# A change to a kernel

A Trainium2 kernel in raw Bass for eight cores. Each change is traced through the code before it is run; then its result is given, and at the end why.

## The inputs

From the reference program:

~~~python
D_MODEL = 1024
BATCH = 1
SEQ = 128
DEPTH = 2
DEC_BATCH = 1
DEC_SEQ = 512
PAST_LEN = 256
GRID_W = 64
HEAD_DIM = 64
RET_HEADS = 4
RWKV_HEADS = 8
MLSTM_HEADS = 4
RET_W = RET_HEADS * HEAD_DIM
RWKV_W = RWKV_HEADS * HEAD_DIM
MLSTM_W = MLSTM_HEADS * HEAD_DIM
MIX_W = RET_W + RWKV_W + MLSTM_W
RWKV_DECAY_RANK = 64
RWKV_A_RANK = 64
RWKV_GATE_RANK = 128
MLSTM_GATES = 2 * 2 * MLSTM_HEADS
RET_IN = 4 * RET_W
RWKV_IN = 3 * RWKV_W + RWKV_DECAY_RANK + RWKV_A_RANK + RWKV_GATE_RANK
MLSTM_IN = 4 * MLSTM_W + MLSTM_GATES
IN_COLS = RET_IN + RWKV_IN + MLSTM_IN
CHUNK = 128
ROPE_BASE = 10000.0
PEER_HEADS = 8
PEER_NKEYS = 128
PEER_EXPERTS = PEER_NKEYS * PEER_NKEYS
PEER_QDIM = 256
PEER_HALF = PEER_QDIM // 2
PEER_TOPK = 16
PEER_BLOCK = 128
DEEPNORM_ALPHA = (2 * DEPTH) ** 0.25
DEEPNORM_BETA = (8 * DEPTH) ** -0.25
LN_EPS = 1e-5
kernel_name = 'hybrid_ret_rwkv7_mlstm_peer_dit_step'
~~~

The reference program's inputs, by name, type and shape, before any split over the cores:

~~~text
x_prompt: float32 [1, 128, 1024]
x_sample: float32 [1, 512, 1024]
c: float32 [1, 1024]
state_ret: float32 [1, 2, 2, 4, 64, 64]
state_rwkv: float32 [1, 2, 2, 8, 64, 64]
state_mlstm_c: float32 [1, 2, 2, 4, 64, 64]
state_mlstm_n: float32 [1, 2, 2, 4, 64]
state_mlstm_m: float32 [1, 2, 2, 4]
c_ctx: float32 [1024]
w_mod: float32 [2, 1024, 6144]
b_mod: float32 [2, 6144]
w_in: float32 [2, 1024, 3856]
w_out: float32 [2, 1024, 1024]
ret_decay: float32 [2, 2, 4]
ret_gn: float32 [2, 2, 256]
rwkv_mu: float32 [2, 1792]
rwkv_w0: float32 [2, 2, 512]
rwkv_w_up: float32 [2, 2, 64, 512]
rwkv_a0: float32 [2, 2, 512]
rwkv_a_up: float32 [2, 2, 64, 512]
rwkv_g_up: float32 [2, 128, 512]
rwkv_kk: float32 [2, 512]
rwkv_ka: float32 [2, 512]
rwkv_rk: float32 [2, 512]
rwkv_gn: float32 [2, 2, 512]
mlstm_conv: float32 [2, 3, 512]
mlstm_gate_bias: float32 [2, 2, 2, 4]
mlstm_gn: float32 [2, 2, 256]
ln1: float32 [2, 2, 1024]
ln2: float32 [2, 2, 1024]
peer_wq: float32 [2, 1024, 2048]
peer_keys: float32 [2, 8, 2, 128, 128]
peer_u: float32 [2, 16384, 1024]
peer_v: float32 [2, 16384, 1024]
~~~

## The kernel

This version passes the check below. Parts that the changes do not touch are left out, as marked.

~~~python
from contextlib import ExitStack
import concourse.bass as bass
from concourse import mybir
P = 128
D_MODEL = 1024
KC = D_MODEL // P
NT = 4
TOK = NT * P
CORES = 8
LAT_CORES = 6
PRE_CORES = CORES - LAT_CORES
OWN_TILES = NT // 2
# ... lines 13 to 16 left out
OWN = 88
DEPTH = 2
HD = 64
CT_RW = 14
CT = CT_RW + 4
COLS = 1 + TOK + 1
IN = TOK
EXPERTS = P * P
TM = 1552
ML_V, ML_O, GATES = 1024, 1280, 1536
TOKEN_PARTS = ((ML_O, 272, 16), (0, 256, 0), (256, 256, 256), (512, 256, 256), (768, 256, 0), (ML_V, 256, 256))
GATE_PART = 0
OWN_CHANNELS = (0, 1, 2, 3, 13, 14, 15)
OWN_COLS = OWN_TILES * P + 16
# ... lines 31 to 58 left out
    def __init__(self, eng, sem, before=0):
        self.eng, self.sem, self.before, self.n = eng, sem, before, 0
    def inc(self, ins):
        self.n += 1
        ins.then_inc(self.sem, 1)
    def sync(self):
        self.eng.wait_ge(self.sem, self.before + self.n)
# ... lines 66 to 68 left out
class Phase:
    def __init__(self, nc, sems):
        self.nc, self.names, self.ctx = nc, sems.split(), ExitStack()
    def __enter__(self):
        self.s = {n: self.ctx.enter_context(self.nc.semaphore(f"{n}_{self.nc.next_id()}")) for n in self.names}
        return self
    def __exit__(self, *a):
        self.ctx.close()
    def sem(self, n):
        return self.s[n]
    def sb(self, name, shape, dt=F32):
        return tile(self.nc, self.ctx, name, shape, dt)
    def meet(self):
        nums = [h.num for h in self.s.values()]
        self.nc.gpsimd.sem_clear(range(min(nums), max(nums) + 1))
        self.nc.all_engine_barrier()
def bc(ap, axis, n):
    v = ap.unsqueeze(axis)
    shape = list(v.shape)
    shape[axis] = n
    return v.to_broadcast(shape)
def tile_cols(t):
    return t * P + 1
def load_all(nc, loads):
    with Phase(nc, "loaded") as ph:
        with nc.Block() as block:
            @block.sync
            def _(sp):
                for to, given in loads:
                    sp.dma_start(to, given).then_inc(ph.sem("loaded"), 16)
                sp.wait_ge(ph.sem("loaded"), 16 * len(loads))
        ph.meet()
def build(nc, D):
    with ExitStack() as ctx:
        def sb(name, shape, dt=F32):
            return tile(nc, ctx, name, shape, dt)
        PS = ctx.enter_context(nc.psum_tensor("PS", [P, 8, 512], F32))
        ident = sb("ident", [P, P])
        ones = sb("ones", [P, P])
        modT = sb("modT", [P, 32])
        scond = sb("scond", [P, KC, 1])
        gcol = sb("gcol", [P, 2, KC])
        keep = sb("keep", [P, NT, 2])
        edge = sb("edge", [P, 1])
# ... lines 113 to 115 left out
        row_loaded = [ctx.enter_context(nc.semaphore(f"row{b}_loaded")) for b in range(BUFS_DENSE + BUFS_OWN)]
# ... lines 117 to 119 left out
        for layer in range(DEPTH):
            last = layer == DEPTH - 1
            src = X if layer else D["x"]
            with ExitStack() as mixer:
                def mb(name, shape, dt=F32):
                    return tile(nc, mixer, name, shape, dt)
                B = {"chan": mb("chan", [P, CT, COLS]),
# ... lines 127 to 169 left out
MOD_W = 2 * D_MODEL
def load_mod(sp, S, D, layer, wm, parts):
    for n in range(KC * len(parts)):
        part, kc = parts[n // KC], n % KC
        if n >= 3:
            sp.wait_ge(S("w_used"), n - 2)
        sp.dma_start(wm[:, n % 3, :], D["w_mod"][layer][kc * P:(kc + 1) * P, part * MOD_W:(part + 1) * MOD_W]).then_inc(S(f"w{n % 3}_loaded"), 16)
def mod_rows(pe, S, PS, scond, ones, bmod, wm, n, bank):
    pe.wait_ge(S(f"w{n % 3}_loaded"), 16 * (n // 3 + 1))
    for c in range(4):
        mm = pe.matmul(PS[0:1, bank + c, :], scond[:, n % KC, :], wm[:, n % 3, c * 512:(c + 1) * 512], start=(n % KC == 0), stop=False)
# ... lines 181 to 189 left out
def load_columns(sp, S, D, layer, M):
    sp.dma_start(M["bmod"][:], D["b_mod"][layer][0:1, 0:MOD_W]).then_inc(S("bias_loaded"), 16)
    load_mod(sp, S, D, layer, M["wm"], (0,))
def make_columns(pe, S, PS, scond, ident, ones, M):
# ... lines 194 to 198 left out
        mm = pe.transpose(PS[:, 4, j:j + 1], M["mrow"][:, j * P:(j + 1) * P], ident[0:1, 0:1])
    mm.then_inc(S("cols_ready"), 1)
def turn_rows(dve, S, PS, modT, M):
    dve.wait_ge(S("rows_ready"), 1)
    dve.tensor_copy(M["mrow"][:], PS[0:1, 0:4, :].rearrange("p b n -> p (b n)")).then_inc(S("rows_kept"), 1)
    keep_columns(dve, S, PS[:, 4, 0:16], modT, 0)
def keep_columns(dve, S, cols, modT, first):
    dve.wait_ge(S("cols_ready"), 1)
    dve.tensor_copy(modT[:, first:first + 16], cols).then_inc(S("mod_ready"), 1)
    dve.wait_ge(S("mod_ready"), 1)
    scale = modT[:, first + 8:first + 16]
    dve.tensor_scalar(scale, scale, 1.0, None, ALU.add).then_inc(S("mod_ready"), 1)
    dve.wait_ge(S("mod_ready"), 2)
def normalise(nc, X, hT, modT, first, PS, ident, nt, hi=None, lo=None, columns=None):
    with Phase(nc, "x_loaded stats_ready var_ready root_ready inv_ready norm_ready turned cols_act cols_dve hi_ready lo_ready " + ("cond_loaded silu_ready " + MOD_COLUMNS if columns else "")) as ph:
        S = ph.sem
        x = ph.sb("nx", [P, nt, D_MODEL])
        xn = ph.sb("nxn", [P, 2, D_MODEL])
        if columns:
            D, scond, ones = columns
# ... lines 219 to 222 left out
        def cols(t):
            return slice(t * P, (t + 1) * P)
        def turned(t, k):
# ... lines 226 to 229 left out
        with nc.Block() as block:
# ... lines 231 to 238 left out
            def _(dve):
# ... lines 240 to 248 left out
                dve.wait_ge(S("root_ready"), 1)
                dve.reciprocal(rs[:, 1, :], rs[:, 0, :]).then_inc(S("inv_ready"), 1)
                dve.wait_ge(S("inv_ready"), 1)
                def norm(t):
                    if t >= 2:
                        dve.wait_ge(S("turned"), t - 1)
                    dve.tensor_scalar(xn[:, t % 2, :], x[:, t, :], mv[:, t, 0:1], rs[:, 1, t:t + 1], ALU.subtract, ALU.mult).then_inc(S("norm_ready"), 1)
                def low_half(t):
                    dve.wait_ge(S("hi_ready"), t + 1)
                    c = cols(t)
                    dve.tensor_tensor(lo[:, :, c], hT[:, :, c], hi[:, :, c].bitcast(F32), ALU.subtract).then_inc(S("lo_ready"), 1)
                for t in range(min(2, nt)):
                    norm(t)
                if columns:
                    turn_rows(dve, S, PS, modT, M)
                for t in range(nt):
                    dve.wait_ge(S("turned"), t + 1)
                    for k in range(HALF_K, KC):
                        dve.tensor_scalar(hT[:, k, cols(t)], turned(t, k), modT[:, first + 8 + k:first + 9 + k], modT[:, first + k:first + k + 1],
                                          ALU.mult, ALU.add).then_inc(S("cols_dve"), 1)
                    if t + 2 < nt:
                        norm(t + 2)
                    if hi is not None and t:
                        low_half(t - 1)
                if hi is None:
# ... lines 274 to 278 left out
            def _(act):
                if columns:
                    act.wait_ge(S("cond_loaded"), 16)
                    act.activation(scond[:], cond[:], ACT.Silu).then_inc(S("silu_ready"), 1)
                    load_rows(act)
                act.wait_ge(S("var_ready"), 1)
                act.activation(rs[:, 0, :], rs[:, 0, :], ACT.Sqrt).then_inc(S("root_ready"), 1)
                for t in range(nt):
                    act.wait_ge(S("turned"), t + 1)
                    for k in range(HALF_K):
                        act.activation(hT[:, k, cols(t)], turned(t, k), ACT.Identity,
                                       scale=modT[:, first + 8 + k:first + 9 + k], bias=modT[:, first + k:first + k + 1]).then_inc(S("cols_act"), 1)
                    if hi is not None:
                        act.wait_ge(S("cols_act"), HALF_K * (t + 1))
                        act.wait_ge(S("cols_dve"), (KC - HALF_K) * (t + 1))
                        act.activation(hi[:, :, cols(t)], hT[:, :, cols(t)], ACT.Copy).then_inc(S("hi_ready"), 1)
                act.wait_ge(S("cols_act"), HALF_K * nt)
            @block.tensor
            def _(pe):
                if columns:
                    pe.wait_ge(S("silu_ready"), 1)
                    make_columns(pe, S, PS, scond, ident, ones, M)
                    pe.wait_ge(S("mod_ready"), 2)
                for t in range(nt):
                    pe.wait_ge(S("norm_ready"), t + 1)
                    for k in range(KC):
                        mm = pe.transpose(turned(t, k), xn[:, t % 2, k * P:(k + 1) * P], ident[:])
                    mm.then_inc(S("turned"), 1)
        ph.meet()
def project_in(nc, D, layer, hh, hl, B, edge, modT, gcol, scond, PS, ident, ones):
    chan, tokm, prm, kkn, gates = B["chan"], B["tokm"], B["prm"], B["kkn"], B["gates"]
    own = layer == DEPTH - 1
    NP, NM = CT + len(TOKEN_PARTS), 2 * KC
    chan_cols = [OWN_COLS if own and i in OWN_CHANNELS else TOK for i in range(CT)]
    width = [P] * CT + [w for _, w, _ in TOKEN_PARTS]
    parts = []
    for i, (at, w, for_all) in enumerate(TOKEN_PARTS):
        for t in range(NT):
            skip = w - for_all if own and t >= OWN_TILES else 0
            if skip < w:
                parts.append((i, t, at, skip, w))
# ... lines 320 to 347 stand in the diff
                sp.dma_start(prm[:], D["prm"][layer]).then_inc(S("prm_loaded"), 16)
                for i in range(NP):
                    if i >= 2:
                        sp.wait_ge(S("split"), i - 1)
                    if i < CT:
                        given = D["w_ch"][layer, i]
                    else:
                        at, w, _ = TOKEN_PARTS[i - CT]
                        given = D["w_tm"][layer][:, :, at:at + w]
                    sp.dma_start(piece(raw, i), given).then_inc(S(f"p{i % 2}_loaded"), 16)
# ... lines 358 to 372 stand in the diff
                    pool.memset(part, 0.0).then_inc(S("zeroed"), 1)
# ... lines 374 to 380 stand in the diff
                    pe.wait_ge(S("squared"), j + 1)
                    if j == 0:
                        pe.wait_ge(S("c_loaded"), 16 * len(loads))
                    for t in range(NT):
# ... lines 385 to 401 stand in the diff
                            mm = pe.matmul(PS[:, i % 2, 0:cols], piece(w, i)[:, k, :], x[:, k, 0:cols], start=(n == 0), stop=(n == 3 * KC - 1))
                            n += 1
# ... lines 404 to 425 stand in the diff
                    if i >= NP:
                        return
                    act.wait_ge(S(f"p{i % 2}_loaded"), 16 * (i // 2 + 1))
                    if i >= 2:
                        if i - 2 < CT:
                            act.wait_ge(S("acc_ready"), i - 1)
                        else:
# ... lines 433 to 475 stand in the diff
                        act.wait_ge(S("gate_in"), 1)
                        for d in range(2):
                            act.activation(lz[:, :, d, :], logf[d], ACT.Abs).then_inc(S("gate_abs"), 1)
                        act.wait_ge(S("gate_abs"), 2)
# ... lines 480 to 573 stand in the diff
SIDES = "solve tok tail z cross av cum".split()
def scan_units(layer):
    if layer < DEPTH - 1:
        return [((0, j, half), (1, NT - 1 - j, half)) for j in range(NT) for half in range(2)]
    lone = [((1, t, 0), (1, t, 1)) for t in range(NT - 1, OWN_TILES - 1, -1)]
    return lone + [((0, j, half), (1, OWN_TILES - 1 - j, half)) for j in range(OWN_TILES) for half in range(2)]
def side_rounds(units):
    order = [(0, n) for n in ("z", "av", "cum")]
    for u in range(len(units)):
        for n in SIDES:
            v = u - 1 if n in ("solve", "tail") else u + 1 if n in ("z", "av", "cum") else u
            if 0 <= v < len(units):
                order.append((v, n))
    order += [(len(units) - 1, n) for n in ("solve", "tail")]
    return {r: i for i, r in enumerate(order)}
def rwkv(nc, D, layer, B, keep, PS, ident, ones):
    with ExitStack() as ctx:
        W = {n: tile(nc, ctx, "r_" + n, s) for n, s in {
            "tri": [P, 2, 2 * P], "masks": [P, 2, 4, P], "lvl": [P, 4, P],
            "lora": [P, 2, 512], "w0": [1, 2, 512], "state": [P, 2, 4, HD]}.items()}
        for n, s in {"s0": [P, 2, P], "bt": [P, 2, P], "kt": [P, 2, P], "KR": [P, 2, 2, P], "GE": [P, 4, 3, P], "L": [P, 4, P], "T": [P, 4, HD],
                     "E": [P, 4, P], "ET": [P, 4, P], "Z": [P, 4, P], "ZT": [P, 4, P], "sg": [P, 2, P], "a": [P, 2, P], "rhn": [P, 4 * HD],
                     "sa": [P, 4 * HD], "eM": [P, 2], "vt": [P, 2, HALF_C], "bk": [P, 2, 2 * HALF_C], "G1": [P, 2, 4, P], "ePC": [P, 2, 2]}.items():
            W[n] = [tile(nc, ctx, f"r_{n}{d}", s) for d in range(2)]
        loads = [(W["tri"][:], D["c_tri"]), (W["masks"][:], D["c_masks"]), (W["lvl"][:], D["c_lvl"]),
                 (W["lora"][:], D["lora"][layer]), (W["state"][:], D["s_rwkv"][layer]), (W["w0"][:], D["w0"][layer])]
        with Phase(nc, "loaded zeroed") as ph:
            with nc.Block() as block:
                @block.sync
                def _(sp):
                    for to, given in loads:
                        sp.dma_start(to, given).then_inc(ph.sem("loaded"), 16)
                    sp.wait_ge(ph.sem("loaded"), 16 * len(loads))
                @block.gpsimd
                def _(pool):
                    zeroed = [W["s0"][0], W["s0"][1], B["Y"], B["la_hist"], B["m_hist"]]
                    for part in zeroed:
                        pool.memset(part[:], 0.0).then_inc(ph.sem("zeroed"), 1)
                    pool.wait_ge(ph.sem("zeroed"), len(zeroed))
            ph.meet()
        rwkv_scan(nc, B, W, PS, ident, ones, keep, scan_units(layer), OWN_TILES if layer == DEPTH - 1 else NT)
def rwkv_scan(nc, B, W, PS, ident, ones, keep, units, out_tiles):
    chan, prm, kkn, Y, hist, state = B["chan"], B["prm"], B["kkn"], B["Y"], B["rwkv_hist"], W["state"]
# ... lines 617 to 621 left out
    with Phase(nc, "dve_step hist_kept " + " ".join(f"{n}{d}" for n in names.split() for d in range(2))) as ph:
        def S(name, d):
            return ph.sem(f"{name}{d}")
        def main(d, b, n=P):
            return PS[:, 4 * d + b, 0:4 * n].rearrange("p (h n) -> p h n", n=n)
        def side(d, at, n):
            return PS[:, 4 * d + 3, at:at + n]
# ... lines 629 to 632 left out
        def where(u, d):
            way, t, half = units[u][d]
            return way, t, half, slice(tile_cols(t), tile_cols(t) + P), t < out_tiles
# ... lines 636 to 640 left out
        with nc.Block() as block:
            @block.tensor
            def _(pe):
                def z_round(u, d):
                    way, t, half, cols, _ = where(u, d)
                    free_side(pe, u, "z", d)
                    c = slice(half * HALF_C, (half + 1) * HALF_C)
                    pe.matmul(side(d, 0, HALF_C), chan[0:64, 12, cols], lora[0:64, way, c], start=True, stop=False)
                    pe.matmul(side(d, 0, HALF_C), ones[0:1, :], W["w0"][0:1, way, c], start=False, stop=True).then_inc(S("side_made", d), 1)
                def av_round(u, d):
                    way, t, half, cols, _ = where(u, d)
                    free_side(pe, u, "av", d)
                    for c in range(2):
                        C = 2 * half + c
                        pe.matmul(side(d, c * P, P), lora[64:128, way, C * P:(C + 1) * P], chan[64:128, 12, cols], start=True, stop=True)
                    for c in range(2):
                        mm = pe.transpose(side(d, HALF_C + c * P, P), chan[:, 8 + 2 * half + c, cols], ident[:])
# ... lines 658 to 670 left out
                def cross_round(u, d):
# ... lines 672 to 674 left out
                    for at, kr, g in ((0, 1, 2), (HALF_C, 0, 1))[:2 if where(u, d)[4] else 1]:
                        for h, j, q, s in HEADS:
                            pe.matmul(side(d, at + h * HD, HD), KR[:, j, kr, :], s0[:, j, (h % 2) * HD:(h % 2 + 1) * HD], start=True, stop=False)
                            mm = pe.matmul(side(d, at + h * HD, HD), GE[:, s, g, :], vt[:, u % 2, h * HD:(h + 1) * HD], start=False, stop=True)
# ... lines 679 to 798 left out
            def _(act):
# ... lines 800 to 802 left out
                def keep_av(u, d):
                    way, t, half, cols, _ = where(u, d)
                    side_is_made(act, u, "av", d)
                    for c in range(2):
                        at = 14 + 4 * way + 2 * half + c
                        act.activation(W["a"][d][:, c, :], side(d, c * P, P), ACT.Sigmoid, bias=prm[:, at:at + 1]).then_inc(S("rate_ready", d), 1)
                    act.activation(W["vt"][d][:, u % 2, :], side(d, HALF_C, HALF_C), ACT.Copy).then_inc(S("side_kept", d), 1)
                def exponents(u, d):
# ... lines 811 to 814 left out
                    act.activation(W["eM"][d][:], both[:, :, 1, first], ACT.Exp, scale=-1.0).then_inc(S("exp_ready", d), 1)
                    act.activation(W["sg"][d][:], both[:, :, 0, :], ACT.Exp, scale=-1.0).then_inc(S("exp_ready", d), 1)
                    act.activation(KR[:, :, 0, :], both[:, :, 0, :], ACT.Exp).then_inc(S("exp_ready", d), 1)
                    act.activation(KR[:, :, 1, :], both[:, :, 1, :], ACT.Exp).then_inc(S("side_kept", d), 1)
                def keep_tok(u, d):
                    side_is_made(act, u, "tok", d)
                    act.activation(W["bk"][d][:, u % 2, :], side(d, 0, 512), ACT.Copy).then_inc(S("side_kept", d), 1)
                def keep_solution(u, d):
                    side_is_made(act, u, "solve", d)
                    act.activation(W["sa"][d][:], side(d, 0, HALF_C), ACT.Copy).then_inc(S("side_kept", d), 1)
# ... lines 825 to 867 left out
            def _(pool):
                def snapshot(u, d):
                    way, _, half, _, _ = where(u, d)
# ... lines 871 to 887 left out
            def _(dve):
                ch = Chain(dve, ph.sem("dve_step"))
                def keys(u, d):
                    way, t, half, cols, _ = where(u, d)
# ... lines 892 to 898 left out
                def features(u, d):
                    way, t, half, cols, _ = where(u, d)
# ... lines 901 to 909 left out
                def start_state(u, d):
                    way, t, half, _, _ = where(u, d)
                    at = NT - 1 - t if way else t
# ... lines 913 to 927 left out
                def begin_inverse(u, d):
                    way = units[u][d][0]
                    rows = PS[:, 4 * d + 1:4 * d + 3, 0:HALF_C].rearrange("p x (j n) -> p x j n", n=P)
                    def turned(i):
# ... lines 932 to 937 left out
                def finish_unit(u, d):
                    way, t, half, _, out = where(u, d)
# ... lines 940 to 954 left out
                def take_cross(u, d):
                    way, t, half, _, out = where(u, d)
# ... lines 957 to 1022 left out
def linear(nc, D, layer, B, keep, PS, ident, ones):
    with ExitStack() as ctx:
        def sb(name, shape, dt=F32):
            return tile(nc, ctx, name, shape, dt)
# ... lines 1027 to 1038 left out
        loads = [(W["cum"][:], D["c_cum"]), (W["negm"][:], D["c_negm"]), (W["dist"][:], D["c_dist"]),
# ... lines 1040 to 1083 left out
def linear_tiles(nc, B, W, PS, ident, ones, keep, step, dirs, tiles):
    chan, tokm, gates, Y = B["chan"], B["tokm"], B["gates"], B["Y"]
# ... lines 1086 to 1095 left out
    with Phase(nc, "cur_ready v_ready qk_turned qk_ready b_ready diag_ready cb_ready logs_ready w_ready s_ready sc_ready "
                   "sct_turned sct_ready out_ready state_ready hist_ready state_read start_read dve_step") as ph:
        S = ph.sem
        with nc.Block() as block:
# ... lines 1100 to 1105 left out
            def _(act):
                for d in dirs:
                    t, c0 = tiles[d], tile_cols(tiles[d])
                    qk, gc, qT, kT = work("qk gc qT kT", d)
# ... lines 1110 to 1133 left out
            def _(dve):
                ch = Chain(dve, S("dve_step"))
                for d in dirs:
                    b, c, gc, diag = work("b c gc diag", d)
                    kept = keep[:, ds(step, 1), d]
# ... lines 1139 to 1144 left out
                for d in dirs:
                    b, c, gl, g, mn, Dm, sm = work("b c gl g mn Dm sm", d)
                    cb = heads(d, 1, P)
# ... lines 1148 to 1160 left out
                for d in dirs:
                    f, sm, ku, qk, cs, SC, Dm = work("f sm ku qk cs SC Dm", d)
# ... lines 1163 to 1176 left out
                for d in dirs:
                    f, num, cs = work("f num cs", d)
# ... lines 1179 to 1201 left out
            def _(pe):
                for d in dirs:
                    gc, qk, kT = work("gc qk kT", d)
# ... lines 1205 to 1243 left out
def mix_out(nc, D, layer, B, src, dst, gcol, PS, ident, ones, sel=None, own_idx=None, own_loaded=None):
    chan, tokm, prm, Y = B["chan"], B["tokm"], B["prm"], B["Y"]
# ... lines 1246 to 1250 left out
    with Phase(nc, SEMS) as ph:
        S = ph.sem
# ... lines 1253 to 1257 left out
        loads = [(W["gup"][:], D["g_up"][layer]), (W["gn"][:], row_bc(D["gn"], layer)), (W["ln"][:], row_bc(D["ln1"], layer)),
                 (W["hsel"][:], D["c_hsel"])]
        x, sq = W["x"], W["sq"]
        with nc.Block() as block:
# ... lines 1262 to 1305 left out
            def _(act):
# ... lines 1307 to 1320 left out
                def second(t):
# ... lines 1322 to 1438 left out
    dve.tensor_scalar(y, y, mv[:, 0:1], mv[:, 3:4], ALU.subtract, ALU.mult).then_inc(S("norm_ready"), 1)
def route(nc, D, layer, hh, hl, PS, ident, nt, picks, slots=None):
    with ExitStack() as ctx:
        iota = tile(nc, ctx, "iota", [P, P])
        with ExitStack() as c2:
# ... lines 1444 to 1448 left out
            with Phase(nc, "e_ready exp_ready slots_ready slots_kept turned dve_step u0_loaded u1_loaded uhi_ready u_split h_ready gelu_ready "
                           "ahead0_stored ahead1_stored ahead2_stored ahead3_stored") as ph:
                K = {n: ph.sb("k_" + n, s, dt) for n, s, dt in (
# ... lines 1452 to 1465 left out
        S = ph.sem
# ... lines 1467 to 1516 left out
        S = ph.sem
# ... lines 1518 to 1533 left out
                pe.sem_inc(S("acc_ready"), 2)
# ... lines 1535 to 1563 left out
                pool.sem_inc(S("split"), 2)
# ... lines 1565 to 1567 left out
                        pool.tensor_tensor(wl[:, b], wt[:, b], wh[:, b].bitcast(F32), ALU.subtract).then_inc(S("split"), 1)
# ... lines 1569 to 1598 left out
    S = ph.sem
# ... lines 1600 to 1683 left out
                ch.inc(dve.tensor_copy(K["at"][:], K["ti"][:]))
# ... lines 1685 to 1714 left out
                ch(dve.tensor_reduce(K["sum"][:], tv[:], AX, ALU.add))
                ch(dve.reciprocal(K["sum"][:], K["sum"][:]))
                dve.tensor_tensor(sl[:, 2, :].rearrange("p (h k) -> p h k", h=8), tv[:], bc(K["sum"][:], 2, TOPK), ALU.mult).then_inc(S("slots_ready"), 1)
# ... lines 1718 to 1751 left out
def spread(nc, D, slots, iota, PS):
    OCT, SETS, BANKS = 8, 4, 7
    ROUNDS = TD // OCT
    QB = NB // 4
    with Phase(nc, "iota_placed first_ready second_ready gated w_ready w_read s0_stored s1_stored") as ph:
        S = ph.sem
# ... lines 1758 to 1812 left out
        S = ph.sem
# ... lines 1814 to 1978 left out
        S = ph.sem
# ... lines 1980 to 2026 left out
        acc = (W["out"], W["sum"][:])[s % 2]
# ... lines 2028 to 2037 left out
        S = ph.sem
        number, index = ph.sb("x_number", [P, P]), ph.sb("x_index", [P, P], U32)
        second, gate = ph.sb("x_second", [P, P]), ph.sb("x_gate", [P, P])
# ... lines 2041 to 2046 left out
        sums = PS[0:OWN, 4:6, :]
# ... lines 2048 to 2119 left out
        S = ph.sem
# ... lines 2121 to 2180 left out
    inc = [(s <= t).astype(float), (s >= t).astype(float)]
# ... lines 2182 to 2233 left out
    rw, ret, mc, mn, mm = [turned(a) for a in state]
# ... lines 2235 to 2259 left out
    ch = np.concatenate([w[..., 1024:2816], w[..., 2816:3328]], -1).reshape(L, KC, P, CT, P)
# ... lines 2261 to 2277 left out
    I = {n: np.asarray(a) for n, a in inputs.items()}
# ... lines 2279 to 2281 left out
    D = {n: nc.dram_tensor(n, a.shape, U32 if n == "c_own" else F32, kind="ExternalInput").ap() for n, a in maps[0].items()}
# ... lines 2283 to 2302 left out
~~~

## The check

Each version is built for the chip and then run in the instruction-level simulator with its race detector on. The run must end, and the outputs must be finite and agree with the reference within bounds. A version can fail by a data race, a semaphore race, a deadlock, NaN or inf, wrong values, a read of memory that it has not written, or a refusal by the build. The simulator fills memory that was never written with NaN and refuses most reads of bytes that still belong to an earlier tile.

## Change 1, to the kernel above

~~~diff
--- before.py
+++ after.py
@@ -320,28 +320,35 @@
     unused = [chan[:, c, 1 + OWN_COLS:COLS - 1] for c in OWN_CHANNELS] + [
         tokm[:, OWN_TILES:NT, at:at + w - for_all] for at, w, for_all in TOKEN_PARTS if for_all < w] if own else []
     KEYS, LOWS, CONVS = range(4, 8), (12, 13), range(CT_RW, CT)
-    SUMS_AFTER, NORM_AFTER = 6, 12
+    SUMS_AFTER, COLS_AFTER, NORM_AFTER = 6, 11, 12
+    turned = [at < 512 for at, _, _ in TOKEN_PARTS]
     def parts_until(i):
         return sum(q[0] < i for q in parts)
-    with Phase(nc, "prm_loaded c_loaded zeroed p0_loaded p1_loaded m0_loaded m1_loaded hi_ready split acc_ready raw_ready taken key_ready squared sums_ready "
-                   "root_wanted root_ready norm_ready spread_ready spread_read silu_done low_done part_ready part_kept summed cols_ready mod_ready "
-                   "gate_in gate_abs gate_exp gate_log dve_step") as ph:
+    def kept(o):
+        mine = turned[parts[o][0]]
+        return ("part_turned" if mine else "part_kept"), sum(turned[q[0]] == mine for q in parts[:o + 1])
+    with Phase(nc, "prm_loaded c_loaded zeroed p0_loaded p1_loaded m0_loaded m1_loaded m2_loaded hi_ready split acc_ready raw_ready raw2_ready mixed taken key_ready squared "
+                   "sums_ready root_wanted root_ready norm_ready spread_ready spread_read silu_done low_done part_ready part_kept part_turned summed mod_kept "
+                   "cols_ready mod_ready gate_in gate_abs gate_exp gate_log dve_step") as ph:
         S = ph.sem
         TW = max(width)
         raw = ph.sb("w_raw", [P, 2, KC * TW])
         hi, lo = ph.sb("w_hi", [P, 2, KC * TW], F32R), ph.sb("w_lo", [P, 2, KC * TW], F32R)
-        wm, acc = ph.sb("wm", [P, 2, MOD_W]), ph.sb("macc", [P, 2, MOD_W])
-        pre, tmp, sq = ph.sb("pre", [P, 2, COLS]), ph.sb("ptmp", [P, 2, TOK]), ph.sb("psq", [P, 2, TOK])
-        turn = ph.sb("turn", [P, 3, NT, 4, 32])
-        cos, sin, gbias, hsel = ph.sb("cos", [P, NT, 32]), ph.sb("sin", [P, NT, 32]), ph.sb("gbias", [P, 16]), ph.sb("hsel", [P, 2])
+        wm, acc = ph.sb("wm", [P, 3, MOD_W]), ph.sb("macc", [P, MOD_W])
+        pre, pre2, sq = ph.sb("pre", [P, 2, COLS]), ph.sb("pre2", [P, 2, COLS]), ph.sb("psq", [P, 2, TOK])
+        turn, half, rest = ph.sb("turn", [P, 4, 4, 32]), ph.sb("half", [P, CT_RW]), ph.sb("rest", [P, CT_RW])
+        cs, gbias, hsel = ph.sb("cs", [P, 2, 2, NT, 32]), ph.sb("gbias", [P, 16]), ph.sb("hsel", [P, 2])
         lz, norm, bcol = ph.sb("lz", [P, NT, 2, 4]), ph.sb("norm", [P, 2, NT, 8]), ph.sb("bcol", [P, 6 * KC])
-        loads = [(cos[:], D["c_cos"]), (sin[:], D["c_sin"]), (gbias[:], D["gbias"][layer]), (hsel[:], D["c_hsel"]), (bcol[:], D["b_modT"][layer])]
+        loads = [(cs[:, 0, 0], D["c_cos"]), (cs[:, 0, 1], D["c_sin"]), (gbias[:], D["gbias"][layer]), (hsel[:], D["c_hsel"]), (bcol[:], D["b_modT"][layer])]
         g4 = gates[:].rearrange("p t (d x h) -> p t d x h", d=2, x=2)
         logf = [g4[:, :, d, 1, :] for d in range(2)]
+        sums = PS[:, 4:8, :].rearrange("p b n -> p (b n)")
         def piece(w, i):
             return w[:, i % 2, 0:KC * width[i]].rearrange("p (k n) -> p k n", k=KC)
         def flat(w, i):
             return w[:, i % 2, 0:KC * width[i]]
+        def taps(c):
+            return [prm[:, 34 + 3 * (c - CONVS[0]) + i:35 + 3 * (c - CONVS[0]) + i] for i in range(3)]
         with nc.Block() as block:
             @block.sync
             def _(sp):
@@ -358,15 +365,16 @@
                     if i == 1:
                         for to, given in loads:
                             sp.dma_start(to, given).then_inc(S("c_loaded"), 16)
-                    n = i - 2
+                    n = i - 1
                     if 0 <= n < NM:
-                        if n >= 2:
-                            sp.wait_ge(S("summed"), n - 1)
+                        if n >= 3:
+                            sp.wait_ge(S("summed"), n - 2)
                         part, kc = 1 + n // KC, n % KC
-                        sp.dma_start(wm[:, n % 2, :], D["w_mod"][layer][kc * P:(kc + 1) * P, part * MOD_W:(part + 1) * MOD_W]).then_inc(S(f"m{n % 2}_loaded"), 16)
+                        sp.dma_start(wm[:, n % 3, :], D["w_mod"][layer][kc * P:(kc + 1) * P, part * MOD_W:(part + 1) * MOD_W]).then_inc(S(f"m{n % 3}_loaded"), 16)
             @block.gpsimd
             def _(pool):
                 pool.memset(pre[:], 0.0).then_inc(S("zeroed"), 1)
+                pool.memset(pre2[:], 0.0).then_inc(S("zeroed"), 1)
                 for c in (0, COLS - 1):
                     pool.memset(chan[:, :, c:c + 1], 0.0).then_inc(S("zeroed"), 1)
                 for part in unused:
@@ -374,7 +382,7 @@
                 for i in range(NP):
                     pool.wait_ge(S("hi_ready"), i + 1)
                     pool.tensor_tensor(flat(lo, i), flat(raw, i), flat(hi, i).bitcast(F32), ALU.subtract).then_inc(S("split"), 1)
-                pool.wait_ge(S("zeroed"), 3 + len(unused))
+                pool.wait_ge(S("zeroed"), 4 + len(unused))
             @block.tensor
             def _(pe):
                 def key_sums(j):
@@ -385,17 +393,22 @@
                         mm = pe.matmul(PS[:, 2, 8 * t + 2 * j:8 * t + 2 * j + 2], sq[:, j % 2, t * P:(t + 1) * P], hsel[:], start=True, stop=True)
                     mm.then_inc(S("sums_ready"), 1)
                 def key_norms(j):
-                    pe.wait_ge(S("norm_ready"), 1)
                     if j:
                         pe.wait_ge(S("spread_read"), j)
                     for t in range(NT):
                         for e in range(2):
                             mm = pe.matmul(PS[e * HD:(e + 1) * HD, 3, t * P:(t + 1) * P], norm[:, 1, t, 2 * j + e:2 * j + e + 1].to_broadcast([P, HD]), ident[:], start=True, stop=True)
                     mm.then_inc(S("spread_ready"), 1)
+                def mod_columns(part):
+                    pe.wait_ge(S("mod_kept"), part + 1)
+                    for j in range(2 * KC):
+                        n = 2 * KC * part + j
+                        mm = pe.matmul(PS[:, 2, 64 + n:65 + n], acc[:, j * P:(j + 1) * P], ones[:, 0:1], start=True, stop=True)
+                    mm.then_inc(S("cols_ready"), 1)
                 for i in range(CT):
                     pe.wait_ge(S("split"), i + 1)
                     if i >= 2:
-                        pe.wait_ge(S("raw_ready"), i - 1)
+                        pe.wait_ge(S("taken"), i - 1)
                     n, cols = 0, chan_cols[i]
                     for k in range(KC):
                         for w, x in ((hi, hh), (hi, hl), (lo, hh)):
@@ -404,22 +417,25 @@
                     mm.then_inc(S("acc_ready"), 1)
                     if 0 <= i - SUMS_AFTER < 4:
                         key_sums(i - SUMS_AFTER)
+                    if i == COLS_AFTER:
+                        pe.wait_ge(S("norm_ready"), 1)
+                        mod_columns(0)
                     if 0 <= i - NORM_AFTER < 4:
                         key_norms(i - NORM_AFTER)
+                pe.wait_ge(S("mod_kept"), 2)
                 for o, (i, t, at, skip, w) in enumerate(parts):
+                    if o == NT:
+                        mod_columns(1)
                     pe.wait_ge(S("split"), CT + i + 1)
                     if o >= 4:
-                        pe.wait_ge(S("part_kept"), o - 3)
+                        name, count = kept(o - 4)
+                        pe.wait_ge(S(name), count)
                     n = 0
                     for k in range(KC):
                         for x, y in ((hh, hi), (hh, lo), (hl, hi)):
                             mm = pe.matmul(PS[:, 4 + o % 4, skip:w], x[:, k, t * P:(t + 1) * P], piece(y, CT + i)[:, k, skip:w], start=(n == 0), stop=(n == 3 * KC - 1))
                             n += 1
                     mm.then_inc(S("part_ready"), 1)
-                pe.wait_ge(S("summed"), NM)
-                for n in range(4 * KC):
-                    mm = pe.matmul(PS[:, 2, 64 + n:65 + n], acc[:, n // (2 * KC), n % (2 * KC) * P:(n % (2 * KC) + 1) * P], ones[:, 0:1], start=True, stop=True)
-                mm.then_inc(S("cols_ready"), 1)
             @block.scalar
             def _(act):
                 def high(i):
@@ -433,43 +449,55 @@
                             act.wait_ge(S("part_ready"), parts_until(i - 2 - CT + 1))
                     act.activation(flat(hi, i), flat(raw, i), ACT.Copy).then_inc(S("hi_ready"), 1)
                 def after(c):
+                    act.wait_ge(S("taken"), c + 1)
                     if c in KEYS:
                         j = c - KEYS[0]
-                        act.wait_ge(S("key_ready"), j + 1)
+                        scale = prm[:, 22 + j:23 + j]
+                        act.activation(kkn[:, j, :], chan[:, c, 1:IN + 1], ACT.Copy, scale=scale).then_inc(S("key_ready"), 1)
                         if j >= 2:
                             act.wait_ge(S("sums_ready"), j - 1)
-                        act.activation(sq[:, j % 2, :], kkn[:, j, :], ACT.Square).then_inc(S("squared"), 1)
+                        act.activation(sq[:, j % 2, :], chan[:, c, 1:IN + 1], ACT.Square, scale=scale).then_inc(S("squared"), 1)
                     elif c in LOWS:
-                        act.wait_ge(S("taken"), c + 1)
                         rows, f = ((slice(0, 64), ACT.Tanh), (slice(0, P), ACT.Sigmoid))[c - LOWS[0]]
                         act.activation(chan[rows, c, 1:IN + 1], chan[rows, c, 1:IN + 1], f).then_inc(S("low_done"), 1)
                     elif c in CONVS:
-                        act.wait_ge(S("taken"), c + 1)
-                        act.activation(chan[:, c, 1:chan_cols[c] + 1], tmp[:, c % 2, 0:chan_cols[c]], ACT.Silu).then_inc(S("silu_done"), 1)
-                def roots():
-                    act.wait_ge(S("root_wanted"), 1)
-                    act.activation(norm[:, 0], norm[:, 0], ACT.Sqrt).then_inc(S("root_ready"), 1)
+                        now = chan[:, c, 1:chan_cols[c] + 1]
+                        act.activation(now, now, ACT.Silu).then_inc(S("silu_done"), 1)
+                def keep_sums(part):
+                    act.wait_ge(S("summed"), KC * (part + 1))
+                    if part:
+                        act.wait_ge(S("cols_ready"), part)
+                    act.activation(acc[:], sums, ACT.Copy).then_inc(S("mod_kept"), 1)
                 high(0)
                 high(1)
-                act.wait_ge(S("zeroed"), 1)
+                act.wait_ge(S("zeroed"), 2)
+                act.wait_ge(S("mixed"), 2)
                 for c in range(CT):
                     act.wait_ge(S("acc_ready"), c + 1)
-                    high(c + 2)
                     if c >= 2:
                         act.wait_ge(S("taken"), c - 1)
-                    act.activation(pre[:, c % 2, 1:1 + chan_cols[c]], PS[:, c % 2, 0:chan_cols[c]], ACT.Copy).then_inc(S("raw_ready"), 1)
+                    cols = chan_cols[c]
+                    left, right = (taps(c)[0], taps(c)[2]) if c in CONVS else (half[:, c:c + 1], None)
+                    act.activation(pre[:, c % 2, 1:1 + cols], PS[:, c % 2, 0:cols], ACT.Copy, scale=left).then_inc(S("raw_ready"), 1)
+                    if right is not None:
+                        act.activation(pre2[:, c % 2, 1:1 + cols], PS[:, c % 2, 0:cols], ACT.Copy, scale=right).then_inc(S("raw2_ready"), 1)
+                    high(c + 2)
                     if c:
                         after(c - 1)
                     if c == SUMS_AFTER + 4:
-                        roots()
+                        act.wait_ge(S("root_wanted"), 1)
+                        act.activation(norm[:, 0], norm[:, 0], ACT.Sqrt).then_inc(S("root_ready"), 1)
+                    if c % KC == 0 and c:
+                        keep_sums(c // KC - 1)
                 after(CT - 1)
-                act.wait_ge(S("zeroed"), 3 + len(unused))
+                act.wait_ge(S("zeroed"), 4 + len(unused))
                 o = 0
                 for i, (at, w, _) in enumerate(TOKEN_PARTS):
                     for t in [q[1] for q in parts if q[0] == i]:
-                        skip = parts[o][3]
-                        act.wait_ge(S("part_ready"), o + 1)
-                        act.activation(tokm[:, t, at + skip:at + w], PS[:, 4 + o % 4, skip:w], ACT.Copy).then_inc(S("part_kept"), 1)
+                        if not turned[i]:
+                            skip = parts[o][3]
+                            act.wait_ge(S("part_ready"), o + 1)
+                            act.activation(tokm[:, t, at + skip:at + w], PS[:, 4 + o % 4, skip:w], ACT.Copy).then_inc(S("part_kept"), 1)
                         o += 1
                     high(CT + i + 2)
                     if i == GATE_PART + 1:
@@ -480,94 +508,93 @@
                         act.activation(lz[:], lz[:], ACT.Exp, scale=-1.0).then_inc(S("gate_exp"), 1)
                         act.wait_ge(S("gate_exp"), 1)
                         act.activation(lz[:], lz[:], ACT.Ln, bias=1.0).then_inc(S("gate_log"), 1)
+                act.wait_ge(S("key_ready"), len(KEYS))
                 act.wait_ge(S("low_done"), 2)
             @block.vector
             def _(dve):
                 ch = Chain(dve, S("dve_step"))
-                def shift(c):
-                    cols = chan_cols[c]
-                    now, t = pre[:, c % 2, 1:cols + 1], tmp[:, c % 2, 0:cols]
-                    ch(dve.tensor_tensor(t, pre[:, c % 2, 0:cols], pre[:, c % 2, 2:cols + 2], ALU.add))
-                    ch(dve.scalar_tensor_tensor(t, t, 0.5, now, ALU.mult, ALU.subtract))
-                    dve.scalar_tensor_tensor(chan[:, c, 1:cols + 1], t, prm[:, c:c + 1], now, ALU.mult, ALU.add).then_inc(S("taken"), 1)
-                    if c in KEYS:
-                        j = c - KEYS[0]
-                        dve.wait_ge(S("taken"), c + 1)
-                        dve.tensor_scalar(kkn[:, j, :], chan[:, c, 1:IN + 1], prm[:, 22 + j:23 + j], None, ALU.mult).then_inc(S("key_ready"), 1)
-                def convolve(c):
-                    cols, t = chan_cols[c], tmp[:, c % 2, 0:chan_cols[c]]
-                    if c - CONVS[0] >= 2:
-                        dve.wait_ge(S("silu_done"), c - CONVS[0] - 1)
-                    f = [prm[:, 34 + 3 * (c - CONVS[0]) + i:35 + 3 * (c - CONVS[0]) + i] for i in range(3)]
-                    ch(dve.tensor_scalar(t, pre[:, c % 2, 0:cols], f[0], None, ALU.mult))
-                    ch(dve.scalar_tensor_tensor(t, pre[:, c % 2, 1:cols + 1], f[1], t, ALU.mult, ALU.add))
-                    dve.scalar_tensor_tensor(t, pre[:, c % 2, 2:cols + 2], f[2], t, ALU.mult, ALU.add).then_inc(S("taken"), 1)
+                def mix(c):
+                    b, cols = c % 2, chan_cols[c]
+                    now = PS[:, b, 0:cols]
+                    right = pre2 if c in CONVS else pre
+                    dve.wait_ge(S("raw_ready"), c + 1)
+                    if c in CONVS:
+                        dve.wait_ge(S("raw2_ready"), c - CONVS[0] + 1)
+                    second = right[:, b, P + 1:P + 2]
+                    ch.inc(dve.tensor_scalar(second, second, edge[:], None, ALU.mult))
+                    ch(dve.scalar_tensor_tensor(now, now, taps(c)[1] if c in CONVS else rest[:, c:c + 1], pre[:, b, 0:cols], ALU.mult, ALU.add))
+                    dve.tensor_tensor(chan[:, c, 1:cols + 1], now, right[:, b, 2:cols + 2], ALU.add).then_inc(S("taken"), 1)
                 def add_mod(n):
-                    dve.wait_ge(S(f"m{n % 2}_loaded"), 16 * (n // 2 + 1))
-                    to, kc = acc[:, n // KC, :], n % KC
+                    dve.wait_ge(S(f"m{n % 3}_loaded"), 16 * (n // 3 + 1))
+                    kc = n % KC
                     if kc == 0:
-                        dve.tensor_scalar(to, wm[:, n % 2, :], scond[:, kc, :], None, ALU.mult).then_inc(S("summed"), 1)
+                        if n:
+                            dve.wait_ge(S("mod_kept"), n // KC)
+                        dve.tensor_scalar(sums, wm[:, n % 3, :], scond[:, kc, :], None, ALU.mult).then_inc(S("summed"), 1)
                     else:
                         dve.wait_ge(S("summed"), n)
-                        dve.scalar_tensor_tensor(to, wm[:, n % 2, :], scond[:, kc, :], to, ALU.mult, ALU.add).then_inc(S("summed"), 1)
-                def key_roots():
+                        dve.scalar_tensor_tensor(sums, wm[:, n % 3, :], scond[:, kc, :], sums, ALU.mult, ALU.add).then_inc(S("summed"), 1)
+                def key_inverses():
                     dve.wait_ge(S("sums_ready"), 4)
                     dve.tensor_scalar(norm[:, 0].rearrange("p t h -> p (t h)"), PS[:, 2, 0:8 * NT], 1e-24, None, ALU.max).then_inc(S("root_wanted"), 1)
-                def key_inverses():
                     dve.wait_ge(S("root_ready"), 1)
                     ch(dve.tensor_scalar(norm[:, 0], norm[:, 0], 1e-12, None, ALU.max))
                     dve.reciprocal(norm[:, 1], norm[:, 0]).then_inc(S("norm_ready"), 1)
                 def scale_keys(j):
                     dve.wait_ge(S("spread_ready"), j + 1)
+                    dve.wait_ge(S("key_ready"), j + 1)
                     dve.tensor_tensor(kkn[:, j, :], kkn[:, j, :], PS[:, 3, :], ALU.mult).then_inc(S("spread_read"), 1)
-                def rotate(i):
-                    at = TOKEN_PARTS[i][0]
-                    qk = tokm[:, :, at:at + 256].rearrange("p t (h z i) -> p t h z i", h=4, z=2)
-                    x1, x2 = qk[:, :, :, 0, :], qk[:, :, :, 1, :]
-                    cb, sbb, r = bc(cos[:], 2, 4), bc(sin[:], 2, 4), [turn[:, n] for n in range(3)]
-                    dve.wait_ge(S("part_kept"), parts_until(i + 1))
-                    ch.inc(dve.tensor_tensor(r[0], x1, cb, ALU.mult))
-                    ch.inc(dve.tensor_tensor(r[1], x2, sbb, ALU.mult))
-                    ch(dve.tensor_tensor(r[2], x1, sbb, ALU.mult))
-                    ch(dve.tensor_tensor(x1, r[0], r[1], ALU.subtract))
-                    ch(dve.tensor_tensor(r[0], x2, cb, ALU.mult))
-                    ch(dve.tensor_tensor(x2, r[0], r[2], ALU.add))
-                    if at:
-                        ch(dve.tensor_scalar(tokm[:, :, at:at + 256], tokm[:, :, at:at + 256], HD ** -0.5, None, ALU.mult))
+                def rotate(o):
+                    i, t, at, _, w = parts[o]
+                    x1, x2 = [PS[:, 4 + o % 4, 0:w].rearrange("p (h z i) -> p h z i", h=4, z=2)[:, :, z, :] for z in range(2)]
+                    to = tokm[:, t, at:at + w].rearrange("p (h z i) -> p h z i", h=4, z=2)
+                    cos, sin = [bc(cs[:, at // 256, z, t, :], 1, 4) for z in range(2)]
+                    r = [turn[:, n] for n in range(4)]
+                    dve.wait_ge(S("part_ready"), o + 1)
+                    ch.inc(dve.tensor_tensor(r[0], x1, cos, ALU.mult))
+                    ch.inc(dve.tensor_tensor(r[1], x2, sin, ALU.mult))
+                    ch.inc(dve.tensor_tensor(r[2], x1, sin, ALU.mult))
+                    dve.tensor_tensor(r[3], x2, cos, ALU.mult).then_inc(S("part_turned"), 1)
+                    ch.sync()
+                    ch.inc(dve.tensor_tensor(to[:, :, 0, :], r[0], r[1], ALU.subtract))
+                    name, count = kept(o)
+                    dve.wait_ge(S(name), count)
+                    ch(dve.tensor_tensor(to[:, :, 1, :], r[3], r[2], ALU.add))
                 dve.wait_ge(S("prm_loaded"), 16)
+                dve.tensor_scalar(half[:], prm[:, 0:CT_RW], 0.5, None, ALU.mult).then_inc(S("mixed"), 1)
+                dve.tensor_scalar(rest[:], prm[:, 0:CT_RW], -1.0, 1.0, ALU.mult, ALU.add).then_inc(S("mixed"), 1)
+                dve.wait_ge(S("mixed"), 2)
                 for c in range(CT):
-                    dve.wait_ge(S("raw_ready"), c + 1)
-                    second = pre[:, c % 2, P + 1:P + 2]
-                    ch(dve.tensor_scalar(second, second, edge[:], None, ALU.mult))
-                    (convolve if c in CONVS else shift)(c)
+                    mix(c)
+                    if 0 <= c - NORM_AFTER < 4:
+                        scale_keys(c - NORM_AFTER)
+                    if c == SUMS_AFTER + 4:
+                        key_inverses()
                     if c < NM:
                         add_mod(c)
-                    if c == SUMS_AFTER + 4:
-                        key_roots()
-                        key_inverses()
-                    if 0 <= c - NORM_AFTER - 1 < 4:
-                        scale_keys(c - NORM_AFTER - 1)
                 dve.wait_ge(S("silu_done"), len(CONVS))
                 ch(dve.tensor_scalar(chan[:, CT - 2:CT, 1:IN + 1], chan[:, CT - 2:CT, 1:IN + 1], HD ** -0.5, None, ALU.mult))
-                dve.wait_ge(S("zeroed"), 3 + len(unused))
+                ch(dve.tensor_scalar(cs[:, 1], cs[:, 0], HD ** -0.5, None, ALU.mult))
+                dve.wait_ge(S("zeroed"), 4 + len(unused))
                 for i in range(len(TOKEN_PARTS)):
                     if i == GATE_PART:
                         dve.wait_ge(S("part_kept"), parts_until(i + 1))
                         dve.tensor_tensor(gates[:], tokm[:, :, GATES:TM], bc(gbias[:], 1, NT), ALU.add).then_inc(S("gate_in"), 1)
-                    elif TOKEN_PARTS[i][0] < 512:
-                        rotate(i)
+                    if turned[i]:
+                        for o in range(parts_until(i), parts_until(i + 1)):
+                            rotate(o)
                     if i == GATE_PART + 2:
                         dve.wait_ge(S("gate_log"), 1)
                         for d in range(2):
                             ch(dve.tensor_scalar(logf[d], logf[d], 0.0, None, ALU.min))
                             ch(dve.tensor_tensor(logf[d], logf[d], lz[:, :, d, :], ALU.subtract))
-                dve.wait_ge(S("cols_ready"), 1)
-                made = PS[:, 2, 64:64 + 4 * KC]
-                dve.tensor_tensor(gcol[:, 0, :], made[:, 0:KC], bcol[:, 2 * KC:3 * KC], ALU.add).then_inc(S("mod_ready"), 1)
-                dve.tensor_tensor(modT[:, 16:32], made[:, KC:3 * KC], bcol[:, 3 * KC:5 * KC], ALU.add).then_inc(S("mod_ready"), 1)
-                dve.tensor_tensor(gcol[:, 1, :], made[:, 3 * KC:4 * KC], bcol[:, 5 * KC:6 * KC], ALU.add).then_inc(S("mod_ready"), 1)
-                dve.wait_ge(S("mod_ready"), 3)
-                ch(dve.tensor_scalar(modT[:, 24:32], modT[:, 24:32], 1.0, None, ALU.add))
+                        dve.wait_ge(S("cols_ready"), 2)
+                        made = PS[:, 2, 64:64 + 4 * KC]
+                        dve.tensor_tensor(gcol[:, 0, :], made[:, 0:KC], bcol[:, 2 * KC:3 * KC], ALU.add).then_inc(S("mod_ready"), 1)
+                        dve.tensor_tensor(modT[:, 16:32], made[:, KC:3 * KC], bcol[:, 3 * KC:5 * KC], ALU.add).then_inc(S("mod_ready"), 1)
+                        dve.tensor_tensor(gcol[:, 1, :], made[:, 3 * KC:4 * KC], bcol[:, 5 * KC:6 * KC], ALU.add).then_inc(S("mod_ready"), 1)
+                        dve.wait_ge(S("mod_ready"), 3)
+                        ch(dve.tensor_scalar(modT[:, 24:32], modT[:, 24:32], 1.0, None, ALU.add))
         ph.meet()
 HALF_C = 2 * P
 HEADS = [(h, h // 2, slice(64 * (h % 2), 64 * (h % 2) + 64), 2 * (h % 2) + h // 2) for h in range(4)]
~~~

### Trace

1. The diff, hunk by hunk.
- Setup: adds `COLS_AFTER`, `turned`, `kept`, and semaphores `m2_loaded`, `raw2_ready`, `mixed`, `part_turned`, `mod_kept`. `wm` goes to 3 slots, `macc` to one row, `ptmp` is removed, and `pre2`, `half`, `rest`, `cs` arrive. `sums` is PSUM banks 4 to 7.
- SP: `n = i - 1`, a ring of three.
- Pool: one more memset, so `zeroed` totals are 4 plus unused.
- PE: waits `taken` instead of `raw_ready`; `mod_columns` moves to i = 11 and o = 4.
- ACT: scaled copies to `pre`/`pre2`, scaled keys, in-place Silu, `keep_sums`.
- DVE: `mix` replaces `shift` and `convolve`; sums go to PSUM; `rotate` reads PSUM per tile; the modulation tail moves earlier.

2. Space. `wm` plus `macc` was 16 KiB + 16 KiB and is 24 + 8 KiB. `pre2` (4112 bytes) replaces `ptmp` (4096). `turn` falls from 6144 to 2048 bytes, and `cs` is 2048 against 1024. The total shrinks.

3. The SP ring. At i = 1, n = 0 enters slot 0; at i = 4, n = 3 waits `summed` 1, which `add_mod(0)` gives. At i = 16, n = 15 waits `summed` 13, from DVE trip 12. `add_mod(15)` waits `m0_loaded` 96, and slot 0 takes n = 0, 3, ..., 15, six loads. Each reuse waits for its last reader, so the count 96 cannot mix two loads in flight.

4. Banks 4 to 7 hold `sums`. Does anything else use them before the token parts? Channels use 0 and 1, key sums and columns use 2, spreads use 3. `add_mod(8)` waits `mod_kept` 1. ACT gives that on trip 8 after `summed` 8, and DVE reached 8 on trip 7, so no cycle. `keep_sums(1)` on trip 16 waits `summed` 16 and `cols_ready` 1. PE waits `mod_kept` 2 before the token parts write banks 4 to 7. That last wait covers DVE's accumulation too.

5. The key path. `key_inverses` on DVE trip 10 waits `sums_ready` 4, made at PE i = 9. ACT on trip 10 waits `root_wanted` after it has given `raw_ready` 11, so DVE's `mix(10)` was able to run. PE at i = 11 waits `norm_ready` after giving `acc_ready` 12; neither ACT trip 10 nor DVE trip 10 needs anything later. `mod_columns(0)` then writes bank 2 after DVE's read of it, because `norm_ready` follows that read. `scale_keys(0)` on trip 12 needs `key_norms(0)` of PE i = 12, already behind `acc_ready` 13. The waits can all be met.

6. Channel banks. For i = 2 PE waits `taken` 1, which is `mix(0)`, the last access of bank 0. ACT's reads precede it: `mix` waits `raw_ready` c + 1, and for channels 14 to 17 also `raw2_ready` c - 13. ACT reuses `pre` slot b only after `taken` c - 1. Bank 0 and bank 1 are therefore never shared at once.

7. Inside `mix(0)`, b = 0, cols = 512. `right = pre2 if c in CONVS else pre`, so `right` is `pre`. The instructions are:
- `second = right[:, b, P + 1:P + 2]`, that is `pre[:, 0, 129:130]`;
- `ch.inc(dve.tensor_scalar(second, second, edge[:], None, ALU.mult))`, a write of column 129;
- `ch(dve.scalar_tensor_tensor(now, now, ..., pre[:, b, 0:cols], ...))`, a read of columns 0 to 511.
Is there a wait between the write of column 129 and the read? `Chain.inc` is printed: it counts and attaches `then_inc`, with no `wait_ge`. The body of `Chain.__call__` is left out, but its argument is an instruction built before the call, so any wait in it comes after the `scalar_tensor_tensor`. Nothing stands between the two.

8. Does queue order on DVE close it? The Trainium skill (VectorE: DVE Perf Modes) says the pipeline drain does not make a same-engine read after write safe, and names stale reads with no semaphore between two consecutive ops. The overlap is real: column 129 lies inside 0:512, and inside 0:272 for the shortened channels. The removed code had `ch(dve.tensor_scalar(second, ...))`. For channels 14 to 17 `second` is in `pre2` and the middle instruction reads `pre`, with the chain's wait before `pre2` is read; those four trips are clean. Trips 0 to 13 each have the unordered pair.

9. Would the stale column change values? The own term now reads PSUM, not the edge-scaled copy, and the final add reads `right[:, b, 2:cols + 2]` after the chain's wait. The stale byte can only reach output 129 as its left neighbour. The lines that set `edge` are left out, so the effect on values is not decided here; the ordering fault stands regardless.

10. Boundary columns. `pre[:, b, 0]` is zeroed by Pool, ACT waits `zeroed` 2, and DVE follows through `raw_ready`. `half` and `rest` reach ACT through `mixed` 2 and DVE through its own wait. `prm` reaches ACT by the same `mixed`, since DVE waited `prm_loaded` first.

11. Rotation. `rotate(4)` reads bank 4 after `part_ready` 5. r[0] to r[2] are covered by `ch.sync()`, r[3] by the wait on `kept(o)`: ("part_turned", 1) for o = 4. PE at o = 8 waits `kept(4)`, the same count, and `part_turned` sits on the last PSUM read, with the three earlier reads ahead of it in DVE's strict FIFO. The next `rotate` writes r only after the chain's final wait. Each operation has one PSUM input at most.

12. Late columns. At o = 4 PE runs `mod_columns(1)` with `mod_kept` 2 already met; DVE waits `cols_ready` 2 at i = 2, after the rotations. In the last layer the first part still has four tiles (skip 256 of 272), so o = 4 is reached. Whether the scaled `ACT.Copy` with a pointer scale meets some builder rule is not shown; ScalarE takes pointer scales generally.

13. Weighing. The ring, the PSUM accumulation, the bank handovers and the rotation are each held by a named wait. The one unheld access is in `mix`: a write of column 129 of `pre` followed at once by a read spanning it, on the first channel of the first layer, present on every schedule. The forecast is that the race detector reports this pair first. The remaining doubt is whether it treats consecutive VectorE instructions as ordered.

Verdict before the run: it fails with a data race (chance of passing: 13 in 100).

### Result

The version failed with a data race.

~~~text
RaceCondition: Single-core race (core 0)
READ(pre_429) without proper synchronization with prior op WRITE(pre_429) which is DVE instruction #44, but this READ is only synchronized with DVE instructions through #43.
Prior Instruction I-1980 : DVE TensorScalarPtr wait:S[raw_ready_398]>=1 out=[dt.float32@pre_429_set+129:[[1028, 128], [1, 1]]] in=[dt.float32@pre_429_set+129:[[1028, 128], [1, 1]], dt.float32@edge_55_set:[[1, 128], [1, 1]]] op0=AluOpType.mult reverse0=False op1=AluOpType.bypass reverse1=False apply_transpose=False is_tensor_scalar_addr=False is_scalar_tensor_tensor=False is_tensor_tensor_scan=False negate_second_output=False  update:S[dve_step_423]++1
Current Instruction I-1981 : DVE TensorScalarPtr out=[dt.float32@PS_set:[[4096, 128], [1, 512]]] in=[dt.float32@PS_set:[[4096, 128], [1, 512]], dt.float32@rest_434_set:[[14, 128], [1, 1]], dt.float32@pre_429_set:[[1028, 128], [1, 512]]] op0=AluOpType.mult reverse0=False op1=AluOpType.add reverse1=False apply_transpose=False is_tensor_scalar_addr=False is_scalar_tensor_tensor=True is_tensor_tensor_scan=False negate_second_output=False  update:S[dve_step_423]++1
~~~

## Trying a fix

Step 7 of the trace found this fault. DVE #44, I-1980, writes `pre_429` at +129; I-1981, the `scalar_tensor_tensor` reading `pre_429` over 512 columns, is synchronized only through #43. The repair can put a wait on `dve_step_423` between them; `mix` alone has this slip among the printed `ch.inc` uses.

~~~diff
--- before.py
+++ after.py
@@ -522,5 +522,5 @@
                         dve.wait_ge(S("raw2_ready"), c - CONVS[0] + 1)
                     second = right[:, b, P + 1:P + 2]
-                    ch.inc(dve.tensor_scalar(second, second, edge[:], None, ALU.mult))
+                    ch(dve.tensor_scalar(second, second, edge[:], None, ALU.mult))
                     ch(dve.scalar_tensor_tensor(now, now, taps(c)[1] if c in CONVS else rest[:, c:c + 1], pre[:, b, 0:cols], ALU.mult, ALU.add))
                     dve.tensor_tensor(chan[:, c, 1:cols + 1], now, right[:, b, 2:cols + 2], ALU.add).then_inc(S("taken"), 1)
~~~

The chain call, as the kernel used it before the change, likely counts the edge write and waits for it, so the following read of `pre` is ordered. No semaphore, count total or tile size changes, and the extra wait depends only on DVE itself, so no cycle arises. The scaled `ACT.Copy` already executed ahead of this message. A later race or a value error from the unscaled own term could still have been hidden; the printed handovers make that the smaller risk. Chance of passing: 85 in 100.

The patched version passed the check.

The run confirms that the changed line orders the pair and that no fault that the check finds hid behind it; the patched version was not run on a chip. The patch cures the fault. That the chain's call waits was a guess at a left-out body, which the pass bears out. The wait also stands in trips 14 to 17, where `second` lies in `pre2` and the middle instruction reads `pre`; there it orders no overlapping bytes.

## Why change 1 failed

The deciding rule is that a read after a write by two VectorE instructions needs a completion wait or an explicit drain between them. The skill page on VectorE perf modes says that the drain does not make such a read safe. Before the change, `shift` and `convolve` ran after `ch(dve.tensor_scalar(second, ...))`, and that wait protected the same overlap.

On a chip the order is equally missing, and the skill page measured stale reads for a [P, 1] scalar operand and for a tile's tail. Whether column 129, read 129 elements into the stream, would come back stale is not measured or run, and the lines that set `edge` are left out.

The trace in hindsight. The forecast was right and for the real cause. Steps 7 and 8 decided it. Step 7 relied on the left-out body of `Chain`'s call only for where a wait could stand, and the passing run bears out that `ch(...)` waits. Step 11 takes the same left-out body for its final wait. The result settles step 13's doubt: the detector does not take consecutive VectorE instructions as ordered. The failing run already settles step 12's open point: it was built, and its message came after the scaled `ACT.Copy` that gives `raw_ready` 1. The patched version's outputs agree with the reference, but with the edge write ordered first, so step 9's question of what a stale column would do to the values stays open.

To carry over. When a change turns a waiting chain call into a bare increment, or lets a new instruction read the buffer next, compare the bytes written with the full range of every following same-engine read up to the next wait that counts that write.
